# A change to a kernel

A Trainium2 kernel in raw Bass. Each change is traced through the code before it is run; then its result is given, and at the end why.

## The inputs

From the reference program:

~~~python
D_MODEL = 1024
BATCH = 1
SEQ = 256
DEPTH = 1
ATT_HEADS = 8
HEAD_DIM = 64
ATT_WIDTH = ATT_HEADS * HEAD_DIM
MOBA_BLOCK = 256
MOBA_TOPK = 3
MOBA_QCHUNK = 32
REL_BUCKETS = 32
REL_MAX_DIST = 128
SSM_WIDTH = D_MODEL // 2
SSM_GROUP = 16
SSM_GROUPS = SSM_WIDTH // SSM_GROUP
SSM_STATE = 64
DT_MIN = 1e-3
DT_MAX = 1e-1
N_BRANCH = 2
IN_WIDTH = 3 * ATT_WIDTH + SSM_WIDTH + N_BRANCH * D_MODEL
N_EXPERTS = 32
TOP_K = 4
D_FF = D_MODEL
SWIGLU_ALPHA = 1.702
SWIGLU_LIMIT = 7.0
MOE_BLOCK = 256
RMS_EPS = 1e-6
N_MOD = 6
kernel_name = "hybrid_s5_moba_moe_adaln_block"
_drawn_inputs = setup_inputs
def setup_inputs(seed: int = 0) -> dict:
    key = jax.random.key(seed)
    ks = iter(jax.random.split(key, 32))
    f32 = jnp.float32
    L, D, G, P, C = DEPTH, D_MODEL, SSM_GROUPS, SSM_STATE, SSM_GROUP
    def nrm(shape, scale):
        return jax.random.normal(next(ks), shape, f32) * scale
    return {
        "x": nrm((BATCH, SEQ, D), 1.0),
        "c": nrm((BATCH, D), 1.0),
        "rel_bias": nrm((REL_BUCKETS, ATT_HEADS), 0.5),
        "w_ada": nrm((L, D, N_MOD * D), 0.5 * D ** -0.5),
        "b_ada": nrm((L, N_MOD * D), 0.02),
        "g_pre_mix": 1.0 + nrm((L, D), 0.05),
        "g_post_mix": 1.0 + nrm((L, D), 0.05),
        "g_pre_ffn": 1.0 + nrm((L, D), 0.05),
        "g_post_ffn": 1.0 + nrm((L, D), 0.05),
        "w_in": nrm((L, D, IN_WIDTH), D ** -0.5),
        "ssm_a_re": -0.5 + nrm((L, G, P), 0.01),
        "ssm_a_im": math.pi * jnp.arange(P, dtype=f32)[None, None, :] + nrm((L, G, P), 0.01),
        "ssm_log_dt": jax.random.uniform(next(ks), (L, G), f32,
                                         minval=math.log(DT_MIN), maxval=math.log(DT_MAX)),
        "ssm_b_re": nrm((L, G, P, C), (2 * C) ** -0.5),
        "ssm_b_im": nrm((L, G, P, C), (2 * C) ** -0.5),
        "ssm_c_re": nrm((L, G, C, P), (2 * P) ** -0.5 * 4.0),
        "ssm_c_im": nrm((L, G, C, P), (2 * P) ** -0.5 * 4.0),
        "ssm_d": nrm((L, SSM_WIDTH), 1.0),
        "w_glu": nrm((L, SSM_WIDTH, 2 * SSM_WIDTH), SSM_WIDTH ** -0.5),
        "w_ssm_out": nrm((L, SSM_WIDTH, D), SSM_WIDTH ** -0.5),
        "w_att_out": nrm((L, ATT_WIDTH, D), ATT_WIDTH ** -0.5),
        "w_out": nrm((L, D, D), D ** -0.5),
        "w_router": nrm((L, D, N_EXPERTS), D ** -0.5),
        "b_router": nrm((L, N_EXPERTS), 0.01),
        "w_exp_in": nrm((L, N_EXPERTS, D, 2 * D_FF), D ** -0.5),
        "b_exp_in": nrm((L, N_EXPERTS, 2 * D_FF), 0.01),
        "w_exp_out": nrm((L, N_EXPERTS, D_FF, D), D_FF ** -0.5),
        "b_exp_out": nrm((L, N_EXPERTS, D), 0.01),
    }
def setup_inputs(seed=0):
    import zlib
    import numpy as np
    out = dict(_drawn_inputs(seed))
    spreads = {}
    factors = {'g_post_ffn': 4.236,
     'ssm_a_re': 6.972,
     'b_router': 4.014,
     'b_exp_in': 8.0,
     'b_exp_out': 8.0}
    for name, (base, spread) in spreads.items():
        noise = np.random.default_rng([zlib.crc32(name.encode()), seed]).standard_normal(out[name].shape)
        drawn = base * np.exp(spread * noise) if base else spread * noise
        out[name] = __import__('jax').numpy.asarray(drawn.astype(out[name].dtype))
    for name, factor in factors.items():
        out[name] = (out[name] * factor).astype(out[name].dtype)
    return out
~~~

## The kernel

This version passes the check below. Parts that the changes do not touch are left out, as marked.

~~~python
from contextlib import ExitStack
import math
import numpy as np
import concourse.bass as bass
from concourse import mybir
F32 = mybir.dt.float32
F32R = mybir.dt.float32r
I32 = mybir.dt.int32
U32 = mybir.dt.uint32
ALU = mybir.AluOpType
ACT = mybir.ActivationFunctionType
AX = mybir.AxisListType.X
P = 128
D = 1024
T = 256
TT = T // P
KD = D // P
HEADS, HD = 8, 64
AW = HEADS * HD
SW = D // 2
KS = SW // P
GROUPS, GC, GP = 32, 16, 64
ST = GROUPS * GP // P
BUCKETS, MAX_DIST = 32, 128
NE, TOPK, FF = 32, 4, 1024
CAP = {"B": P, "H": P // 2, "Q": P // 4}
UNIT = P // 2
LIMIT, ALPHA = 7.0, 1.702
EPS = 1e-6
MASKED = -1.0e30
NOWHERE = 1000.0
GELU_C = math.sqrt(2.0 / math.pi)
ROUND = 12582912.0
C_ID, C_ONE, C_TRI, C_IOTA = 0, P, 2 * P, 3 * P
C_EVEN = 4 * P
C_ODD = C_EVEN + 1
C_KEY = C_ODD + 1
C_KEYC = C_KEY + NE
C_E = C_KEYC + 1
C_RANK = C_E + 1
C_HALF = C_RANK + NE
C_DIAG = C_HALF + P
C_HOT = C_DIAG + NE
N_HOT = 2 * T - 1
C_QUART = C_HOT + N_HOT
C_N = C_QUART + 2 * P
MIX = ["sc1a", "sc1b", "sh1a", "sh1b", "u", "gt1a", "q", "gt1b", "k", "sh2a", "v", "sh2b", "ga0", "ga1",
       "sc2a", "gs0", "sc2b", "gs1", "gt2a", "glu", "gt2b", "ao", "so", "wo0", "wo1"]
ADA = ["sc1a", "sc1b", "sh1a", "sh1b", "gt1a", "gt1b", "sh2a", "sh2b", "sc2a", "sc2b", "gt2a", "gt2b"]
ADA_BANK = [4, 5, 4, 5, 3, 3, 3, 3, 0, 1, 0, 1]
SPLIT_ADA = 4
ADA_HEAD = {1: 8, 2: 9, 4: 10, 5: 11}
ADA_ROW = {n: 2 * ["sh1", "sc1", "gt1", "sh2", "sc2", "gt2"].index(n[:3]) + (n[3] == "b") for n in ADA}
MIX_SLOTS = 4
PW = 4096
GATHERS = ["B", "QQHH", "HHH", "QBQ", "HHH", "QBQ", "HHH", "QBQ", "HHH", "QBQ", "HQQ"]
KIND = "".join(GATHERS)
FIRST_OF = [sum(map(len, GATHERS[:g])) for g in range(len(GATHERS) + 1)]
GROUP_OF = [g for g, kinds in enumerate(GATHERS) for _ in kinds]
assert len(KIND) == NE and KIND[0] == "B"
WIDTH = [sum(CAP[k] for k in kinds) for kinds in GATHERS]
COLUMN = [sum(CAP[KIND[q]] for q in range(FIRST_OF[GROUP_OF[p]], FIRST_OF[GROUP_OF[p] + 1])
              if "BHQ".index(KIND[q]) < "BHQ".index(KIND[p]) or (KIND[q] == KIND[p] and q < p)) for p in range(NE)]
XE_W = max(WIDTH)
BY_SIZE = [p for kind in "BHQ" for p in range(NE) if KIND[p] == kind]
N_BIG, N_HALF = KIND.count("B"), KIND.count("H")
SLOTS = 14
SLOT_W = 2048
SLOT_AT = [8, 9, 10, 11, 2, 3, 4, 5, 6, 7, 0, 1, 12, 13]
def parts(g):
    n = 512 // WIDTH[g]
    return [(g, k, n) for k in range(0, KD, n)]
ROUNDS = parts(0)
FIRST_ROUNDS = len(ROUNDS)
ROUNDS_AT = {p: [] for p in range(NE)}
# ... lines 76 to 80 left out
THROUGH = [sum(r[0] <= g for r in ROUNDS) for g in range(len(GATHERS))]
CHUNK = [sum(2 if q == "B" else 1 for q in KIND[:p]) for p in range(NE + 1)]
LOADS = [(0, "in", k) for k in range(8)] + [(0, "out", k) for k in range(4)] + [(1, "in", k) for k in range(8)]
# ... lines 84 to 86 left out
LOAD = {what: n for n, what in enumerate(LOADS)}
PASSES = -(-(T - CAP["Q"]) // UNIT)
FILLS = []
# ... lines 90 to 97 left out
FILL = {(name, b): f for f, (name, b, _) in enumerate(FILLS)}
def used_up(n):
    return 1 + max(f for f, (name, _, _) in enumerate(FILLS) if name == MIX[n])
def emptied(f):
    who = FILLS[f][2]
    return who, sum(x[2] == who for x in FILLS[:f + 1])
# ... lines 104 to 134 left out
    def __init__(self, eng, sem):
        self.eng, self.sem, self.n, self.at = eng, sem, 0, 0
    def do(self, ins):
        ins.then_inc(self.sem, 1)
        self.n += 1
    def settle(self):
        self.eng.wait_ge(self.sem, self.at + self.n)
def build(nc, x, c, rel_bias, w_ada, b_ada, g_pre_mix, g_post_mix, g_pre_ffn, g_post_ffn, w_in,
# ... lines 143 to 146 left out
    with ctx:
        def sb(name, shape, dt=F32):
            return ctx.enter_context(nc.sbuf_tensor(name, shape, dt))
        def sem(name):
            return ctx.enter_context(nc.semaphore(name))
# ... lines 152 to 161 left out
        with ExitStack() as mixer:
            ring = mixer.enter_context(nc.sbuf_tensor("ring", [P, MIX_SLOTS + 2, PW], F32))
            work = mixer.enter_context(nc.sbuf_tensor("work", [P, 19712], F32))
        ring_w = sb("ring_w", [P, SLOTS, SLOT_W])
        sb("gap0", [P, SLOT_W])
        xe = sb("xe", [P, 2, KD, XE_W])
        aT = sb("aT", [P, 4, 4, P])
        pickT = sb("pickT", [P, 2, T])
        sel = sb("sel", [P, 2, 2 * P], F32R)
# ... lines 171 to 177 left out
        b1_hl = sb("b1_hl", [P, D], F32R)
        quart = sb("quart", [P, 2 * P])
        psum = ctx.enter_context(nc.psum_tensor("psum", [P, 8, 512], F32))
        bank = [psum[:, i, :] for i in range(8)]
        bu_re, bu_im = psum[:, 0:2, 0:T], psum[:, 0:2, T:2 * T]
        at = [0]
        def carve(n):
            at[0] += n
            assert at[0] <= 19712
            return work[:, at[0] - n:at[0]]
        ident = cst[:, C_ID:C_ID + P]
        ones = cst[:, C_ONE:C_ONE + P]
# ... lines 190 to 216 left out
        BT = btct[:, 0:1024].rearrange("p (r j s) -> p r j s", r=2, j=4)
        CT = btct[:, 1024:2048].rearrange("p (r j s) -> p r j s", r=2, j=4)
# ... lines 219 to 246 left out
        def routing(n):
            ro[0] += n
            assert ro[0] <= 2048
            return route[:, ro[0] - n:ro[0]]
# ... lines 251 to 267 left out
        def little(n):
            sm[0] += n
            assert sm[0] <= 832
            return small[:, sm[0] - n:sm[0]]
# ... lines 272 to 278 left out
        lam, theta, rho, ec, es, zre, zim, m1, m2, m3, m4 = (little(16) for _ in range(11))
# ... lines 280 to 288 left out
        key_col, rank, over = little(1), little(1), little(1)
# ... lines 290 to 308 left out
        v_step, g_step = sem("v_step"), sem("g_step")
# ... lines 310 to 326 left out
        rg_ready, rg_turned, rgT_ready, pos_ready = sem("rg_ready"), sem("rg_turned"), sem("rgT_ready"), sem("pos_ready")
        order_done, order_ready, perm_done = sem("order_done"), sem("order_ready"), sem("perm_done")
        perm_read = sem("perm_read")
        over_ready, over_done = sem("over_ready"), sem("over_done")
        b1_hi_ready, b1_ready = sem("b1_hi_ready"), sem("b1_ready")
        pick_ready, pick_g_ready, sel_ready = sem("pick_ready"), sem("pick_g_ready"), sem("sel_ready")
        gathered, xe_in, pick_turned, pickT_ready = sem("gathered"), sem("xe_in"), sem("pick_turned"), sem("pickT_ready")
        up_done, g_ready, u_ready, gate_th, act_ready = (
            sem("up_done"), sem("g_ready"), sem("u_ready"), sem("gate_th"), sem("act_ready"))
# ... lines 336 to 341 left out
        def broadcast(vec, n0, n1):
            return vec[0:1, n0:n1].broadcast_to([P, n1 - n0])
        def moe_source(e, which, k):
            if which == "in":
                return w_exp_in[0][e, k * P:(k + 2) * P, :].rearrange("o (p j) n -> (o p) (j n)", j=2)
            return w_exp_out[0][e, 2 * k * P:2 * (k + 1) * P, :].rearrange("o (p j) n -> (o p) (j n)", j=2)
        def slot_w(s):
            return ring_w[:, SLOT_AT[s], :]
        def arrivals(n):
            s = n % SLOTS
            return 16 * sum(m % SLOTS == s and not (LOADS[m][1] == "in" and LOADS[m][2] % 2) for m in range(n + 1))
        def freed(n):
            p, which, k = LOADS[n]
            if (which, k) == ("out", 3):
                return y_ready, p + 1
            s = n % SLOTS
            return w_free[s], sum(m % SLOTS == s and LOADS[m][1:] != ("out", 3) for m in range(n + 1))
        def is_big(p):
            return KIND[p] == "B"
        def act_width(p):
            return 256 if KIND[p] == "Q" else 512
        def acc(a, n):
            return bank[4 + n][:, a * 256:(a + 1) * 256]
        def by_tile(v):
            return v.rearrange("p (m t) -> p m t", m=2)
        def unit(eng, steps):
            steps.do(eng.tensor_tensor(n1, e_re, e_re, ALU.mult))
            steps.do(eng.tensor_tensor(n2, e_im, e_im, ALU.mult))
            steps.settle()
            steps.do(eng.tensor_tensor(n1, n1, n2, ALU.add))
            steps.settle()
            steps.do(eng.tensor_scalar(n1, n1, -0.5, 1.5, ALU.mult, ALU.add))
            steps.settle()
            steps.do(eng.tensor_tensor(e_re, e_re, n1, ALU.mult))
            steps.do(eng.tensor_tensor(e_im, e_im, n1, ALU.mult))
            steps.settle()
        def double(eng, steps, n, tiles):
            def over_t(v):
                v = v[:, tiles]
                return v.rearrange("p (s o) -> p s o", o=1).broadcast_to([P, tiles.stop - tiles.start, n])
# ... lines 382 to 392 left out
        def level(eng, steps, n):
            unit(eng, steps)
            double(eng, steps, n, slice(0, ST))
            steps.do(eng.tensor_tensor(n1, e_re, e_re, ALU.mult))
            steps.do(eng.tensor_tensor(n2, e_im, e_im, ALU.mult))
            steps.settle()
            steps.do(eng.tensor_tensor(e_im, e_re, e_im, ALU.mult))
            steps.settle()
            steps.do(eng.tensor_scalar(e_im, e_im, 2.0, None, ALU.mult))
            steps.do(eng.tensor_tensor(e_re, n1, n2, ALU.subtract))
            steps.settle()
        def slot(s, k):
            return ring[:, s, :].rearrange("p (k n) -> p k n", k=k)
        block = ctx.enter_context(nc.Block())
        @block.sync
        def _(sp):
# ... lines 409 to 431 left out
            for n, name in enumerate(MIX):
# ... lines 433 to 440 left out
                if n >= MIX_SLOTS:
                    before = MIX[n - MIX_SLOTS]
                    if before in ADA:
                        m = ADA.index(before)
                        sp.wait_ge(ada_done if m < SPLIT_ADA else ada_summed, m + 1)
                    else:
                        sp.wait_ge(fill_done, used_up(n - MIX_SLOTS))
# ... lines 448 to 500 left out
        def _(pool):
            G = Steps(pool, g_step)
            gtt = pool.tensor_tensor
            def gchain(ins):
                G.do(ins)
                G.settle()
# ... lines 507 to 510 left out
            def root(n, bias):
                gchain(pool.tensor_scalar(ms[:, n:n + 1], ss[:, n:n + 1], 1.0 / D, bias, ALU.mult, ALU.add))
                gtt(rstd[:, n:n + 1], ms[:, n:n + 1], nhalf[:, 0:1], ALU.pow).then_inc(rstd_ready, 1)
# ... lines 514 to 527 left out
            def bias_matrix(h):
                if h >= 2:
                    pool.wait_ge(logits_ready, h - 1)
                else:
                    pool.wait_ge(vcol_ready, 1)
                for a, (lo, hi) in enumerate(((0, P), (P, 3 * P))):
                    src = bass.AP(tensor=bias_rows.tensor, offset=h * P * 512 + T - 1 - a * P,
                                  ap=[[511, P], [1, hi - lo]])
                    pool.dma_start(bias_m[h % 2][:, lo:hi], src).then_inc(bias_in[h % 2], 16)
# ... lines 537 to 583 left out
            for h in range(2):
                low = slice((2 * h + 1) * NE, (2 * h + 2) * NE)
                gtt(b1_hl[low, :], b1_raw[low, :], b1_hl[low, :].bitcast(F32), ALU.subtract).then_inc(b1_ready, 1)
            pool.wait_ge(b1_ready, 2)
            for n in range(TT):
# ... lines 589 to 591 left out
        def _(pe):
            def arrive(name):
                n = MIX.index(name)
                pe.wait_ge(slot_in[n % MIX_SLOTS], 16 * (n // MIX_SLOTS + 1))
                return n % MIX_SLOTS
            def free_bank(f):
                if f >= 2:
                    who, count = emptied(f - 2)
                    pe.wait_ge(emptied_sem[who], count)
                return bank[4 + f % 2]
# ... lines 602 to 609 left out
            def ada(n):
# ... lines 611 to 621 left out
                pe.wait_ge(ada_summed, n + 1)
                pe.matmul(bank[ADA_BANK[n]], ones, ada_acc[:, n % 2, :], start=n >= SPLIT_ADA, stop=True).then_inc(ada_done, 1)
            def features(name, b, k_n, rhs, between=None):
                s = MIX.index(name) % MIX_SLOTS
# ... lines 626 to 636 left out
            def tokens(name, a, lhs):
                s = MIX.index(name) % MIX_SLOTS
                f = FILL[(name, a)]
                out_b = free_bank(f)
                w = slot(s, 8)
                for k in range(KD):
                    mm = pe.matmul(out_b[:, :], lhs[:, k, a * P:(a + 1) * P], w[:, k, :],
                                   start=k == 0, stop=k == KD - 1)
                mm.then_inc(fill_done, 1)
# ... lines 646 to 718 left out
            def scores(h):
                if h >= 2:
                    pe.wait_ge(pT_ready, h - 1)
                if h == 0:
                    pe.wait_ge(act_emptied, emptied(FILL[("v", 1)])[1])
                r = 64 * (h % 2)
                o = bank[6 + h % 2]
                for a in range(TT):
                    mm = pe.matmul(o[:, a * P:a * P + (a + 1) * P], qT[r:r + 64, h // 2, a * P:(a + 1) * P],
                                   kT[r:r + 64, h // 2, 0:(a + 1) * P], start=True, stop=True,
                                   tile_position=(r, 0))
                mm.then_inc(s_done, 1)
            scores(0)
            scores(1)
            def values(h):
                pe.wait_ge(pT_ready, h + 1)
                if h % 2 == 0 and h >= 2:
                    pe.wait_ge(att_ready, h // 2)
                if h == 0:
                    pe.wait_ge(ada_emptied, 8)
                r = 64 * (h % 2)
                o = bank[3][r:r + 64, 0:T]
                pe.matmul(o, vv[:, 0, h * HD:(h + 1) * HD], pt_m[h % 2][:, 0:T], start=True, stop=False,
                          tile_position=(0, r))
                pe.matmul(o[:, P:T], vv[:, 1, h * HD:(h + 1) * HD], pt_m[h % 2][:, T:3 * P],
                          start=False, stop=True, tile_position=(0, r)).then_inc(pv_done, 1)
            for h in range(HEADS):
                if 0 < h < HEADS - 1:
# ... lines 747 to 784 left out
            def turn_h2(a):
                pe.wait_ge(normed, TT + a + 1)
                for n in range(2):
                    if a:
                        pe.wait_ge(rT_ready, n + 1)
                    for k in range(4):
                        mm = pe.transpose(bank[6 + n][:, k * P:(k + 1) * P],
                                          h2[:, a, (4 * n + k) * P:(4 * n + k + 1) * P], ident)
                    mm.then_inc(h_turned, 1)
            def logits(a):
                pe.wait_ge(rT_ready, 2 * a + 2)
                for k in range(KD):
                    pe.matmul(bank[a][:, 0:NE], rT[:, k, a * P:(a + 1) * P], wr[:, k, :], start=k == 0, stop=False)
                pe.matmul(bank[a][:, 0:NE], ones[0:1, :], br[:, :], start=False, stop=True).then_inc(logit_done, 1)
            pe.wait_ge(ada_emptied, len(ADA))
            pe.wait_ge(moe_in, 128)
# ... lines 801 to 805 left out
            pe.matmul(bank[3][:, 0:NE], tri, msk[:, 0, :], start=True, stop=True)
            pe.matmul(bank[3][:, NE:2 * NE], ones, msk[:, 0, :], start=True, stop=False)
            pe.matmul(bank[3][:, NE:2 * NE], tri, msk[:, 1, :], start=False, stop=True)
            pe.matmul(bank[3][:, 2 * NE:3 * NE], ones, msk[:, 0, :], start=True, stop=False)
            pe.matmul(bank[3][:, 2 * NE:3 * NE], ones, msk[:, 1, :], start=False, stop=True).then_inc(rank_done, 1)
            def h2_part(a, k):
                first = 2 * P * (k // 2) + k % 2
                return h2[:, a, first:2 * P * (k // 2 + 1):2]
            def gather(n, out_b):
                g, k0, k_n = ROUNDS[n]
                pe.wait_ge(pick_ready, g + 1)
                w = WIDTH[g]
                for j in range(k_n):
                    k = k0 + j
                    for a in range(TT):
                        mm = pe.matmul(out_b[:, j * w:(j + 1) * w], h2_part(a, k), pick[:, g % 2, a, 0:w],
                                       start=a == 0, stop=a == TT - 1)
                mm.then_inc(gathered, 1)
            pe.wait_ge(rg_ready, 1)
            for a in range(TT):
                mm = pe.transpose(bank[2][0:2 * NE, a * P:(a + 1) * P], rg[:, a, :], ident)
            mm.then_inc(rg_turned, 1)
            for n in range(FIRST_ROUNDS):
                gather(n, bank[4 + n])
            pe.wait_ge(pos_ready, 1)
            pe.matmul(bank[1][0:1, 2 * NE:3 * NE], cst[0:NE, C_E:C_E + 1], pos[0:NE, :], start=True, stop=True
                      ).then_inc(order_done, 1)
            pe.wait_ge(rgT_ready, 1)
            pe.wait_ge(order_ready, 1)
            for a in range(TT):
                pe.matmul(bank[0][:, a * NE:(a + 1) * NE], rgT[0:NE, a * P:(a + 1) * P], pos[0:NE, :],
                          start=True, stop=True)
            for a in range(TT):
                mm = pe.matmul(bank[1][:, a * NE:(a + 1) * NE], rgT[NE:2 * NE, a * P:(a + 1) * P], pos[NE:2 * NE, :],
                               start=True, stop=True)
            mm.then_inc(perm_done, 1)
            pe.wait_ge(over_ready, 1)
            pe.matmul(bank[2][0:1, 0:2], over, ones[:, 0:2], start=True, stop=True).then_inc(over_done, 1)
            def begin_sums():
                for a in range(TT):
                    for n in range(4):
                        pe.matmul(acc(a, n), rgT[NE:2 * NE, a * P:(a + 1) * P], b2all[:, 256 * n:256 * n + 256],
                                  start=a == 0, stop=False, skip_group_check=True)
            left = [None]
            def shared_bank(copied, count):
                if left[0]:
                    pe.wait_ge(*left[0])
                left[0] = (copied, count)
                return bank[3]
            def arrived(p, which, k):
                n = LOAD[(p, which, k)]
                led = k - k % 2 if which == "in" else k
                pe.wait_ge(w_in_sem[LOAD[(p, which, led)] % SLOTS], arrivals(LOAD[(p, which, led)]))
                return slot_w(n % SLOTS), w_free[n % SLOTS]
            def up(p, h):
                c = CHUNK[p] + h
                if c:
                    pe.wait_ge(u_ready, c)
                if p > 1:
                    pe.wait_ge(y_copied, p - 1)
                if c == 0:
                    pe.wait_ge(perm_read, 1)
                g = GROUP_OF[p]
                pe.wait_ge(xe_in, THROUGH[g])
                rows = xe[:, g % 2, :, COLUMN[p]:COLUMN[p] + CAP[KIND[p]]]
                for k in range(8):
                    w, free = arrived(p, "in", k)
                    for b in range(2):
                        if is_big(p):
                            mm = pe.matmul(bank[b], rows[:, k, :], w[:, FF * b + 512 * h:FF * b + 512 * h + 512],
                                           start=k == 0, stop=False, skip_group_check=True)
                        elif KIND[p] == "H":
                            for n in range(2):
                                mm = pe.matmul(bank[b][64 * n:64 * n + 64, :], rows[:, k, :],
                                               w[:, FF * b + 512 * n:FF * b + 512 * n + 512], start=k == 0, stop=False,
                                               tile_position=(0, 64 * n), skip_group_check=True)
                        else:
                            for n in range(4):
                                mm = pe.matmul(bank[0][32 * n:32 * n + 32, 256 * b:256 * b + 256], rows[:, k, :],
                                               w[:, FF * b + 256 * n:FF * b + 256 * n + 256], start=k == 0 and b == 0, stop=False,
                                               tile_position=(0, 32 * n), skip_group_check=True)
                    if h == 1 or not is_big(p):
                        mm.then_inc(free, 1)
                pe.wait_ge(sel_ready, p + 1)
                for b in range(2):
                    if KIND[p] == "Q":
                        for i in range(2):
                            mm = pe.matmul(bank[0][:, 256 * b:256 * b + 256], sel[:, p % 2, i * P:(i + 1) * P],
                                           b1_hl[:, 512 * b + 256 * i:512 * b + 256 * i + 256], start=False, stop=i == 1,
                                           skip_group_check=True)
                    else:
                        half = slice(64 * h, 64 * h + 64) if is_big(p) else slice(0, P)
                        mm = pe.matmul(bank[b], sel[half, p % 2, 0:P], b1_hl[half, 512 * b:512 * b + 512],
                                       start=False, stop=True, skip_group_check=True)
                mm.then_inc(up_done, 1)
            def turn_act(p, h):
                c = CHUNK[p] + h
                out_b = shared_bank(aT_ready, c + 1)
                pe.wait_ge(act_ready, c + 1)
                for s in range(act_width(p) // 256):
                    for j in range(2):
                        q = 2 * s + j
                        mm = pe.transpose(out_b[:, q * P:(q + 1) * P], act_t[:, c % 2, 256 * s + j:256 * s + 256:2], ident)
                mm.then_inc(act_turned, 1)
            def down(p, s):
                c = CHUNK[p] + (s // 2 if is_big(p) else 0)
                if s == 0:
                    if p:
                        pe.wait_ge(y_copied, p)
                    if is_big(p):
                        pe.wait_ge(u_ready, CHUNK[p + 1] + 1)
                if s % 2 == 0:
                    pe.wait_ge(aT_ready, c + 1)
                w, free = arrived(p, "out", s)
                for j in range(2):
                    first, last = s == 0 and j == 0, s == 3 and j == 1
                    if KIND[p] == "Q":
                        for n in range(4):
                            mm = pe.matmul(bank[2][32 * n:32 * n + 32, 0:256], aT[:, c % 4, j, 32 * s:32 * s + 32],
                                           w[:, D * j + 256 * n:D * j + 256 * n + 256], start=first, stop=last,
                                           tile_position=(0, 32 * n), skip_group_check=True)
                        continue
                    lhs = aT[:, c % 4, 2 * (s % 2) + j, :]
                    for n in range(2):
                        rhs = w[:, D * j + 512 * n:D * j + 512 * n + 512]
                        if is_big(p):
                            mm = pe.matmul(bank[(2, 0)[n]], lhs, rhs, start=first, stop=last, skip_group_check=True)
                        else:
                            mm = pe.matmul(bank[2][64 * n:64 * n + 64, :], lhs[:, 64 * (s // 2):64 * (s // 2) + 64], rhs,
                                           start=first, stop=last, tile_position=(0, 64 * n), skip_group_check=True)
                if s == 3:
                    mm.then_inc(y_ready, 1)
                else:
                    mm.then_inc(free, 1)
            def turn_pick(p):
                out_b = shared_bank(pickT_ready, p + 1)
                pe.wait_ge(pick_g_ready, p + 1)
                for a in range(TT):
                    mm = pe.transpose(out_b[:, a * P:(a + 1) * P], pick_g[:, a, :], ident)
                mm.then_inc(pick_turned, 1)
            def combine(p):
                pe.wait_ge(pickT_ready, p + 1)
                pe.wait_ge(y_copied, p + 1)
                c = CHUNK[p]
                for a in range(TT):
                    turned = pickT[:, p % 2, a * P:(a + 1) * P]
                    for n in range(4):
                        if is_big(p):
                            mm = pe.matmul(acc(a, n), turned, y_out[:, (c + n // 2) % 4, 256 * (n % 2):256 * (n % 2) + 256],
                                           start=False, stop=p == NE - 1, skip_group_check=True)
                        elif KIND[p] == "H":
                            m = 2 * (n % 2) + n // 2
                            rows = slice(64 * (n % 2), 64 * (n % 2) + 64)
                            mm = pe.matmul(acc(a, m), turned[rows], y_out[rows, c % 4, 256 * (m % 2):256 * (m % 2) + 256],
                                           start=False, stop=p == NE - 1, tile_position=(rows.start, 0), skip_group_check=True)
                        else:
                            rows = slice(32 * n, 32 * n + 32)
                            mm = pe.matmul(acc(a, n), turned[rows], y_out[rows, c % 4, 0:256],
                                           start=False, stop=p == NE - 1, tile_position=(rows.start, 0), skip_group_check=True)
                if p == NE - 1:
                    mm.then_inc(acc_ready, 1)
            gathers = iter(range(FIRST_ROUNDS, len(ROUNDS)))
            pe.wait_ge(b1_ready, 2)
            for p in range(NE):
                up(p, 0)
                if p == 0:
                    begin_sums()
                if p and is_big(p - 1):
                    turn_act(p - 1, 1)
                for s in range(4):
                    if p:
                        down(p - 1, s)
                    if s < len(ROUNDS_AT[p]):
                        n = next(gathers)
                        gather(n, shared_bank(xe_in, n + 1))
                    if s == max(2, len(ROUNDS_AT[p]) - 1):
                        turn_pick(p)
                turn_act(p, 0)
                if is_big(p):
                    up(p, 1)
                if p:
                    combine(p - 1)
            for s in range(4):
                down(NE - 1, s)
            combine(NE - 1)
            pe.wait_ge(route_ready, 1)
            more = pe.value_load(flag[0:1, 0:1], min_val=0, max_val=1)
            with pe.If(more > 0):
                with pe.Fori(0, PASSES * NE) as f:
                    pe.wait_ge(x_pick, f + 1)
                    for k in range(8):
                        for a in range(TT):
                            pe.matmul(bank[3][:, k * 64:k * 64 + 64], h2_part(a, k), pick[:, 0, a, 0:64],
                                      start=a == 0, stop=a == TT - 1)
                    for a in range(TT):
                        mm = pe.transpose(bank[2][:, a * P:(a + 1) * P], pick_g[:, a, :], ident)
                    mm.then_inc(x_gathered, 1)
                    pe.wait_ge(x_in_place, f + 1)
                    for s in range(8):
                        led = s - s % 2
                        last = max(n for n in range(len(LOADS)) if n % SLOTS == led)
                        pe.wait_ge(w_in_sem[led], f * 16 + arrivals(last) + 16)
                        for b in range(2):
                            for n in range(2):
                                pe.matmul(bank[b][64 * n:64 * n + 64, :], xe[:, 0, s, 0:64],
                                          slot_w(s)[:, FF * b + 512 * n:FF * b + 512 * n + 512], start=s == 0, stop=False,
                                          tile_position=(0, 64 * n), skip_group_check=True)
                    for b in range(2):
                        mm = pe.matmul(bank[b], sel[:, 0, 0:P], b1_hl[:, 512 * b:512 * b + 512], start=False, stop=True,
                                       skip_group_check=True)
                    mm.then_inc(x_up, 1)
                    pe.wait_ge(x_act, f + 1)
# ... lines 1018 to 1023 left out
                    for s in range(4):
                        last = max(n for n in range(len(LOADS)) if n % SLOTS == 8 + s)
                        pe.wait_ge(w_in_sem[8 + s], f * 16 + arrivals(last) + 16)
                        for j in range(2):
                            for n in range(2):
                                mm = pe.matmul(bank[2][64 * n:64 * n + 64, :],
                                               aT[:, 0, 2 * (s % 2) + j, 64 * (s // 2):64 * (s // 2) + 64],
                                               slot_w(8 + s)[:, D * j + 512 * n:D * j + 512 * n + 512],
                                               start=s == 0 and j == 0, stop=s == 3 and j == 1, tile_position=(0, 64 * n),
                                               skip_group_check=True)
                    mm.then_inc(x_y, 1)
                    pe.wait_ge(x_copied, f + 1)
# ... lines 1036 to 1043 left out
        def _(act):
# ... lines 1045 to 1075 left out
            def empty(name, b, dst, func=ACT.Copy, scale=1.0):
                f = FILL[(name, b)]
                act.wait_ge(fill_done, f + 1)
                act.activation(dst, bank[4 + f % 2][:, :], func, scale=scale).then_inc(act_emptied, 1)
            def two(view, b):
                return view[:, 2 * b:2 * b + 2, :].rearrange("p k t -> p (k t)")
# ... lines 1082 to 1091 left out
            def pair_out(j):
                act.wait_ge(pv_done, 2 * j + 2)
                act.activation(attT[:, j, :], bank[3][:, 0:T], ACT.Copy).then_inc(att_ready, 1)
# ... lines 1095 to 1121 left out
            def square_x1(n):
                act.wait_ge(x1_ready, n + 1)
                act.activation(junk, xs[:, n, :], ACT.Square, accum_out=ss[:, n:n + 1]).then_inc(x1_squares, 1)
                act.wait_ge(x1_squares, n + 1)
# ... lines 1126 to 1137 left out
            def turned(a):
                for n in range(2):
                    act.wait_ge(h_turned, 4 + 2 * a + n + 1)
                    act.activation(rT[:, 4 * n:4 * n + 4, a * P:(a + 1) * P],
                                   bank[6 + n].rearrange("p (k t) -> p k t", k=4), ACT.Copy).then_inc(rT_ready, 1)
# ... lines 1143 to 1148 left out
            act.wait_ge(logit_done, 2)
            act.activation(b1_hl[:, :], b1_raw[:, :], ACT.Copy).then_inc(b1_hi_ready, 1)
            for a in range(TT):
                act.wait_ge(top_ready, a + 1)
# ... lines 1153 to 1156 left out
            def rows_in(n, in_b):
                act.wait_ge(gathered, n + 1)
                g, k0, k_n = ROUNDS[n]
                act.activation(xe[:, g % 2, k0:k0 + k_n, 0:WIDTH[g]],
                               in_b[:, 0:k_n * WIDTH[g]].rearrange("p (k s) -> p k s", k=k_n), ACT.Copy).then_inc(xe_in, 1)
            def gate_tanh(p, h):
                act.wait_ge(g_ready, CHUNK[p] + h + 1)
                w = act_width(p)
                act.activation(th_c[:, 0:w], g_c[:, 0:w], ACT.Tanh, scale=ALPHA / 2).then_inc(gate_th, 1)
            def act_in(p, h):
                c = CHUNK[p] + h
                act.wait_ge(act_turned, c + 1)
                w = act_width(p)
                act.activation(aT[:, c % 4, :, :].rearrange("p q s -> p (q s)")[:, 0:w], bank[3][:, 0:w], ACT.Copy
                               ).then_inc(aT_ready, 1)
            def pick_in(p):
                act.wait_ge(pick_turned, p + 1)
                act.activation(pickT[:, p % 2, :], bank[3][:, 0:T], ACT.Copy).then_inc(pickT_ready, 1)
            def y_in(p):
                act.wait_ge(y_ready, p + 1)
                for n in range(2 if is_big(p) else 1):
                    w = act_width(p)
                    last = act.activation(y_out[:, (CHUNK[p] + n) % 4, 0:w], bank[(2, 0)[n]][:, 0:w], ACT.Copy)
                last.then_inc(y_copied, 1)
# ... lines 1181 to 1215 left out
        def _(dve):
            V = Steps(dve, v_step)
            tt, ts, stt = dve.tensor_tensor, dve.tensor_scalar, dve.scalar_tensor_tensor
            def chain(ins):
                V.do(ins)
                V.settle()
# ... lines 1222 to 1240 left out
            for cc in (6.28125, c2, rest - c2):
                chain(stt(theta, m1, -cc, theta, ALU.mult, ALU.add))
            ts(theta, theta, 3.1415925, -3.1415925, ALU.min, ALU.max).then_inc(theta_ready, 1)
            dve.wait_ge(sine_ready, 3)
            chain(tt(ec, ec, ec, ALU.mult))
# ... lines 1246 to 1266 left out
            def over_c(v):
                return v.rearrange("p (s o) -> p s o", o=1).broadcast_to([P, ST, GC])
# ... lines 1269 to 1297 left out
            def empty_ada(n):
                name = ADA[n]
                src = bank[ADA_BANK[n]]
                dve.wait_ge(ada_done, n + 1)
                v = slice(512 * (name[3] == "b"), 512 * (name[3] == "b") + 512)
                if name[:2] == "sh":
                    dve.tensor_copy(row_b[:, v], src).then_inc(ada_emptied, 1)
                    return
                row, g_in = {"sc1": (row_a, g_pre_in), "gt1": (row_g, g_mix_in), "sc2": (row_a, g_ffn_in),
                             "gt2": (row_g2, g_post_in)}[name[:3]]
                dve.wait_ge(g_in, 16)
                stt(row[:, v], src, 1.0 if name[:2] == "sc" else 0.0, row[:, v], ALU.add, ALU.mult).then_inc(ada_emptied, 1)
            sum_ada(0)
            sum_ada(1)
# ... lines 1312 to 1319 left out
            dve.wait_ge(scaled, 1)
            def shift(half):
                dve.wait_ge(ada_done, 3 + half)
                v = slice(512 * half, 512 * half + 512)
                V.do(tt(xs[:, 0, v], xs[:, 0, v], bank[4 + half], ALU.add))
                tt(xs[:, 1, v], xs[:, 1, v], bank[4 + half], ALU.add).then_inc(normed, 1)
            shift(0)
            sum_ada(3)
# ... lines 1328 to 1338 left out
            def skip(j):
                dve.wait_ge(y_done, 2 * j + 2)
                stt(uT[:, j, :], uT[:, j, :], dcol[:, j:j + 1], bank[2][:, 0:T],
                    ALU.mult, ALU.add).then_inc(y_read, 1)
# ... lines 1343 to 1376 left out
            def gelu():
                skip(3)
                dve.wait_ge(y_read, 4)
                chain(tt(gt_, yv, yv, ALU.mult))
                chain(ts(gt_, gt_, 0.044715, 1.0, ALU.mult, ALU.add))
                tt(gt_, gt_, yv, ALU.mult).then_inc(gelu_in, 1)
            def head(h):
# ... lines 1384 to 1391 left out
                chain(dve.reduce_max(m1[:, 1:2], lo[:, P:3 * P], AX))
                ts(mx, m1[:, 0:2], -1.0, None, ALU.mult).then_inc(max_ready, 1)
                dve.wait_ge(exp_done, 2 * h + 2)
                chain(dve.reciprocal(m2[:, 0:2], sums))
# ... lines 1396 to 1431 left out
            def largest(a):
                dve.wait_ge(logit_done, a + 1)
                chain(dve.tensor_copy(lgr[:, a, :], bank[a][:, 0:NE]))
                chain(dve.max(top[:, a, :], lgr[:, a, :]))
                V.do(dve.max_index(idx[:, a, :], top[:, a, :], lgr[:, a, :]))
                ts(ms2[:, a:a + 1], top[:, a, 0:1], -1.0, None, ALU.mult).then_inc(top_ready, 1)
# ... lines 1438 to 1442 left out
            def by_choice(v):
                return v[:, :, 0:TOPK].rearrange("p a (j o) -> p a j o", o=1).broadcast_to([P, TT, TOPK, NE])
# ... lines 1445 to 1464 left out
            def picked():
                V.settle()
                dve.sem_inc(pick_ready, 1)
# ... lines 1468 to 1474 left out
            chain(dve.tensor_reduce(rank, key_cmp, AX, ALU.add))
            ts(pos, cst[:, C_RANK:C_RANK + NE], rank, None, ALU.is_equal).then_inc(pos_ready, 1)
            chain(tt(key_col, key_col, cst[:, C_KEYC:C_KEYC + 1], ALU.subtract))
            V.do(ts(over, rank, N_BIG - 0.5, -64.0 * (CAP["B"] - CAP["H"]), ALU.is_gt, ALU.mult))
            chain(ts(key_cmp[:, 0:1], rank, N_BIG + N_HALF - 0.5, -64.0 * (CAP["H"] - CAP["Q"]), ALU.is_gt, ALU.mult))
            chain(ts(over, over, key_cmp[:, 0:1], 64.0 * CAP["B"], ALU.add, ALU.add))
            tt(over, key_col, over, ALU.is_gt).then_inc(over_ready, 1)
            dve.wait_ge(order_done, 1)
            dve.tensor_copy(order[:, :].rearrange("o (r e) -> o r e", r=PASSES),
# ... lines 1484 to 1488 left out
            V.settle()
            dve.sem_inc(perm_read, 1)
            def spread(v, n):
                return v.rearrange("p (o s) -> p o s", o=1).broadcast_to([P, n, v.shape[1]])
            def pick_rows(g):
                if g >= 2:
                    dve.wait_ge(gathered, THROUGH[g - 2])
                for kind in "BHQ":
                    places = [p for p in range(FIRST_OF[g], FIRST_OF[g + 1]) if KIND[p] == kind]
                    if not places:
                        continue
                    n, cap, col = len(places), CAP[kind], COLUMN[places[0]]
                    step = places[1] - places[0] if n > 1 else 1
                    assert places == list(range(places[0], places[0] + n * step, step))
                    for a in range(TT):
# ... lines 1504 to 1508 left out
            def pick_gates(p):
                if p:
                    dve.wait_ge(pick_turned, p)
                for a in range(TT):
                    row, gate = rowp[:, a, p:p + 1], gatp[:, a, p:p + 1]
                    cap = CAP[KIND[p]]
                    last = ts(pick_g[:, a, :].rearrange("p (o s) -> p o s", s=cap), spread(iota[:, 0:cap], P // cap), row, gate,
                              ALU.is_equal, ALU.mult)
                    if a == 0:
                        V.do(last)
                last.then_inc(pick_g_ready, 1)
            def select(p):
                if p >= 2:
                    dve.wait_ge(up_done, CHUNK[p - 1])
                mask = {"B": ones, "H": cst[:, C_HALF:C_HALF + P], "Q": quart[:, :]}[KIND[p]]
                ts(sel[:, p % 2, 0:mask.shape[1]], mask, pos[:, p:p + 1], None, ALU.mult).then_inc(sel_ready, 1)
            def chunk(p, h):
                c = CHUNK[p] + h
                dve.wait_ge(up_done, c + 1)
                if c:
                    dve.wait_ge(act_ready, c)
                w = act_width(p)
                g, u, th = g_c[:, 0:w], u_c[:, 0:w], th_c[:, 0:w]
                ts(g, bank[0][:, 0:w], LIMIT, None, ALU.min).then_inc(g_ready, 1)
                ts(u, bank[0][:, 256:512] if KIND[p] == "Q" else bank[1], LIMIT, -LIMIT, ALU.min, ALU.max).then_inc(u_ready, 1)
                dve.wait_ge(g_ready, c + 1)
                dve.wait_ge(u_ready, c + 1)
                chain(stt(u, u, 1.0, g, ALU.add, ALU.mult))
                dve.wait_ge(gate_th, c + 1)
                if c >= 2:
                    dve.wait_ge(act_turned, c - 1)
                stt(act_t[:, c % 2, 0:w], th, 1.0, u, ALU.add, ALU.mult).then_inc(act_ready, 1)
            dve.wait_ge(over_done, 1)
            chain(ts(m1[0:1, 0:1], bank[2][0:1, 0:1], 0.5, None, ALU.is_gt))
            dve.tensor_copy(flag[0:1, 0:1], m1[0:1, 0:1]).then_inc(route_ready, 1)
            pick_gates(0)
            select(0)
            for p in range(NE):
                if p in FIRST_OF and GROUP_OF[p] + 1 < len(GATHERS):
                    pick_rows(GROUP_OF[p] + 1)
                if p:
                    pick_gates(p)
                if p + 1 < NE:
                    select(p + 1)
                chunk(p, 0)
                if is_big(p):
                    chunk(p, 1)
            dve.wait_ge(route_ready, 1)
            more = dve.value_load(flag[0:1, 0:1], min_val=0, max_val=1)
            with dve.If(more > 0):
                dve.wait_ge(acc_ready, 1)
                for n in range(PASSES):
                    for p in range(NE):
                        shift = CAP[KIND[p]] + n * UNIT
                        q = n * NE + p
                        V.do(ts(rowx[:, :, q:q + 1], rowp[:, :, p:p + 1], -float(shift), None, ALU.add))
# ... lines 1565 to 1568 left out
                with dve.Fori(0, PASSES * NE) as f:
                    dve.wait_ge(x_done, f + 1)
                    for a in range(TT):
                        row = rowx[:, a, bass.ds(f, 1)]
                        ts(pick[:, 0, a, 0:UNIT], iota[:, 0:UNIT], row, None, ALU.is_equal)
                        ts(pick_g[:, a, :].rearrange("p (o s) -> p o s", o=2), spread(iota[:, 0:UNIT], 2), row,
                           gatx[:, a, bass.ds(f, 1)], ALU.is_equal, ALU.mult)
                    ts(sel[:, 0, 0:P], cst[:, C_HALF:C_HALF + P], posx[:, bass.ds(f, 1)], None, ALU.mult).then_inc(x_pick, 1)
                    dve.wait_ge(x_up, f + 1)
                    ts(g_c, bank[0], LIMIT, None, ALU.min).then_inc(x_g, 1)
                    ts(u_c, bank[1], LIMIT, -LIMIT, ALU.min, ALU.max).then_inc(x_u, 1)
                    dve.wait_ge(x_u, 2 * f + 1)
                    stt(u_c, u_c, 1.0, g_c, ALU.add, ALU.mult).then_inc(x_u, 1)
# ... lines 1582 to 1595 left out
_INS = ["x", "c", "rel_bias", "w_ada", "b_ada", "g_pre_mix", "g_post_mix", "g_pre_ffn", "g_post_ffn", "w_in",
        "ssm_a_re", "ssm_a_im", "ssm_log_dt", "ssm_b_re", "ssm_b_im", "ssm_c_re", "ssm_c_im", "ssm_d", "w_glu",
        "w_ssm_out", "w_att_out", "w_out", "w_router", "b_router", "w_exp_in", "b_exp_in", "w_exp_out", "b_exp_out"]
def kernel(**inputs):
# ... lines 1600 to 1603 left out
    for name in _INS:
        a = np.ascontiguousarray(inputs[name])
        arrays[f"in_{name}"] = a
        args.append(nc.dram_tensor(f"in_{name}", a.shape, mybir.dt.from_np(a.dtype), kind="ExternalInput").ap())
    arrays["in_const"] = constants()
    args.append(nc.dram_tensor("in_const", (P, C_N), F32, kind="ExternalInput").ap())
    args.append(nc.dram_tensor("bias_line", (HEADS, N_HOT), F32, kind="Internal").ap())
    args.append(nc.dram_tensor("bias_rows", (HEADS, P, 512), F32, kind="Internal").ap())
    args.append(nc.dram_tensor("out_0", (1, T, D), F32, kind="ExternalOutput").ap())
# ... lines 1613 to 1616 left out
~~~

## The check

Each version is built for the chip and then run in the instruction-level simulator with its race detector on. The run must end, and the outputs must be finite and agree with the reference within bounds. A version can fail by a data race, a semaphore race, a deadlock, NaN or inf, wrong values, a read of memory that it has not written, or a refusal by the build. The simulator fills memory that was never written with NaN and refuses most reads of bytes that still belong to an earlier tile.

## Change 1, to the kernel above

~~~diff
--- before.py
+++ after.py
@@ -840,7 +840,7 @@
                                start=True, stop=True)
             mm.then_inc(perm_done, 1)
             pe.wait_ge(over_ready, 1)
-            pe.matmul(bank[2][0:1, 0:2], over, ones[:, 0:2], start=True, stop=True).then_inc(over_done, 1)
+            pe.matmul(bank[6][0:1, 0:2], over, ones[:, 0:2], start=True, stop=True).then_inc(over_done, 1)
             def begin_sums():
                 for a in range(TT):
                     for n in range(4):
@@ -863,8 +863,6 @@
                     pe.wait_ge(u_ready, c)
                 if p > 1:
                     pe.wait_ge(y_copied, p - 1)
-                if c == 0:
-                    pe.wait_ge(perm_read, 1)
                 g = GROUP_OF[p]
                 pe.wait_ge(xe_in, THROUGH[g])
                 rows = xe[:, g % 2, :, COLUMN[p]:COLUMN[p] + CAP[KIND[p]]]
@@ -898,6 +896,25 @@
                         mm = pe.matmul(bank[b], sel[half, p % 2, 0:P], b1_hl[half, 512 * b:512 * b + 512],
                                        start=False, stop=True, skip_group_check=True)
                 mm.then_inc(up_done, 1)
+            def up_first():
+                pe.wait_ge(perm_read, 1)
+                pe.wait_ge(xe_in, THROUGH[0])
+                pe.wait_ge(pos_ready, 1)
+                for k in range(8):
+                    w, free = arrived(0, "in", k)
+                    for h in range(2):
+                        for b in range(2):
+                            mm = pe.matmul(bank[2 * h + b], xe[:, 0, k, 0:P], w[:, FF * b + 512 * h:FF * b + 512 * h + 512],
+                                           start=k == 0, stop=False, skip_group_check=True)
+                    mm.then_inc(free, 1)
+                pe.wait_ge(sel_ready, 1)
+                for h in range(2):
+                    half = slice(64 * h, 64 * h + 64)
+                    for b in range(2):
+                        mm = pe.matmul(bank[2 * h + b], sel[half, 0, 0:P], b1_hl[half, 512 * b:512 * b + 512],
+                                       start=False, stop=True, skip_group_check=True)
+                    mm.then_inc(up_done, 1)
+                left[0] = (u_ready, 2)
             def turn_act(p, h):
                 c = CHUNK[p] + h
                 out_b = shared_bank(aT_ready, c + 1)
@@ -967,9 +984,11 @@
             gathers = iter(range(FIRST_ROUNDS, len(ROUNDS)))
             pe.wait_ge(b1_ready, 2)
             for p in range(NE):
-                up(p, 0)
                 if p == 0:
+                    up_first()
                     begin_sums()
+                else:
+                    up(p, 0)
                 if p and is_big(p - 1):
                     turn_act(p - 1, 1)
                 for s in range(4):
@@ -981,7 +1000,7 @@
                     if s == max(2, len(ROUNDS_AT[p]) - 1):
                         turn_pick(p)
                 turn_act(p, 0)
-                if is_big(p):
+                if is_big(p) and p:
                     up(p, 1)
                 if p:
                     combine(p - 1)
@@ -1528,9 +1547,10 @@
                 if c:
                     dve.wait_ge(act_ready, c)
                 w = act_width(p)
+                gate, upper = (bank[2], bank[3]) if c == 1 else (bank[0], bank[1])
                 g, u, th = g_c[:, 0:w], u_c[:, 0:w], th_c[:, 0:w]
-                ts(g, bank[0][:, 0:w], LIMIT, None, ALU.min).then_inc(g_ready, 1)
-                ts(u, bank[0][:, 256:512] if KIND[p] == "Q" else bank[1], LIMIT, -LIMIT, ALU.min, ALU.max).then_inc(u_ready, 1)
+                ts(g, gate[:, 0:w], LIMIT, None, ALU.min).then_inc(g_ready, 1)
+                ts(u, bank[0][:, 256:512] if KIND[p] == "Q" else upper, LIMIT, -LIMIT, ALU.min, ALU.max).then_inc(u_ready, 1)
                 dve.wait_ge(g_ready, c + 1)
                 dve.wait_ge(u_ready, c + 1)
                 chain(stt(u, u, 1.0, g, ALU.add, ALU.mult))
@@ -1539,7 +1559,7 @@
                     dve.wait_ge(act_turned, c - 1)
                 stt(act_t[:, c % 2, 0:w], th, 1.0, u, ALU.add, ALU.mult).then_inc(act_ready, 1)
             dve.wait_ge(over_done, 1)
-            chain(ts(m1[0:1, 0:1], bank[2][0:1, 0:1], 0.5, None, ALU.is_gt))
+            chain(ts(m1[0:1, 0:1], bank[6][0:1, 0:1], 0.5, None, ALU.is_gt))
             dve.tensor_copy(flag[0:1, 0:1], m1[0:1, 0:1]).then_inc(route_ready, 1)
             pick_gates(0)
             select(0)
~~~

### Trace

1. The diff, hunk by hunk.
 - Hunk 1: the `over` matmul writes `bank[6][0:1, 0:2]`, formerly bank 2.
 - Hunk 2: `up` loses its `c == 0` wait on `perm_read`.
 - Hunk 3: new `up_first` fills banks 0 to 3 for both halves of place 0. It touches `xe`, the weight slots, `w_free`, `sel`, `b1_hl`, `up_done`, and sets `left[0] = (u_ready, 2)`.
 - Hunk 4: place 0 calls `up_first()` and then `begin_sums()`; other places call `up(p, 0)`.
 - Hunk 5: `up(p, 1)` is skipped for p = 0.
 - Hunk 6: DVE `chunk` reads banks 2 and 3 when c == 1.
 - Hunk 7: DVE reads the flag from bank 6.

2. Bank 6 before the new write. `turn_h2` fills banks 6 and 7, and ACT's `turned(a)` reads them and raises `rT_ready`. `logits(1)` waits `rT_ready` at 2*1+2 = 4, so both banks have been read for both token tiles. The first-round gathers use `bank[4 + n]`. `WIDTH[0]` is 128, so `parts(0)` has k_n = 4 and two rounds, in banks 4 and 5. Nothing printed has bank 6 pending when the `over` matmul runs.

3. Can `begin_sums` overwrite bank 6 while DVE reads the flag? It writes `acc(0, 2)` in bank 6. DVE runs `chain(ts(m1..., bank[6]...))`, and `chain` settles, so that read is complete before DVE goes on to `select(0)`, which raises `sel_ready` to 1. PE's `up_first` has `pe.wait_ge(sel_ready, 1)` ahead of `begin_sums`. The read is closed by that line. The accumulate bits are also fine: the Trainium skill's PSUM page says a first matmul clears its bank's bits over the quadrants it writes. `acc(0, n)` with start clears the whole of each bank, and `acc(1, n)` then overwrites the clear columns.

4. Banks 0 and 1 in `up_first`. Permutation and order results are read by DVE before `V.settle()` and `sem_inc(perm_read, 1)`. The first line of `up_first` waits for `perm_read`, so the wait removed from `up` has moved here. Only c = 0 used it, and `up(0, 0)` is no longer called.

5. Banks 2 and 3 in `up_first`. Bank 2 held the transposed `rg`; PE already waited `rgT_ready`. The flag is no longer there. Bank 3 held the rank matmuls. Its DVE results feed the picks and `rank`, and `rank` feeds `pos` through the settled chain. The new wait on `pos_ready` and the wait on `perm_read`, raised later after a settle, cover those readers. The PE writers of both banks are earlier on PE's queue, where the Trainium skill's TensorE page gives matmuls start and completion in program order.

6. Accumulation groups. For k = 0, each of four banks gets one full 512-column matmul with start. For k = 1 to 7 they accumulate. The bias matmul then adds and stops. Bank 2h+b pairs with weight columns `FF*b + 512*h`, and the bias uses `half` = 64h to 64h+64 and columns 512b to 512b+512, the same products as `up(0, h)`. `COLUMN[0]` is 0 and `CAP["B"]` is 128, so `xe[:, 0, k, 0:P]` is the old `rows`. Do row tiles collide? The half-K bias matmuls at h = 0 write banks 0 and 1, those at h = 1 write banks 2 and 3. The two row halves never share a bank.

7. Weights. `arrived(0, "in", k)` waits on the leading load of each pair. The free increment is once per k, after both halves have read the slot, with mm the h = 1, b = 1 matmul. Formerly it was once per k in `up(0, 1)`. The totals seen by `freed` are unchanged: one use per slot for k = 0 to 7.

8. `up_done` and DVE. `up_done` goes to 1 on the last h = 0 bias matmul and to 2 on the last h = 1. Chunk 0 waits 1 and reads banks 0 and 1. Chunk 1 waits 2, plus `act_ready` at 1, and reads banks 2 and 3 with w = 512. `CHUNK[0] + 1` is the only chunk numbered 1, and place 1 starts at chunk 2, so `c == 1` picks exactly the right one. `g_c` and `u_c` are reused only after `act_ready` 1, by which time the tanh and the final stt of chunk 0 are complete.

9. Bank 3's next writer on PE. Group 1 is `QQHH`, width 32+32+64+64 = 192, k_n = 2, four rounds, n = 2 to 5. Group 1 is needed by `up(1, 0)` through `xe_in` at THROUGH[1] = 6, so those gathers must issue in place 0's loop. The first calls `shared_bank(xe_in, 3)`, which now waits `u_ready` at 2. That increment is on chunk 1's read of bank 3. The overwrite is closed.

10. Can that wait lock? `u_ready` 2 needs DVE through chunk 0, which needs `gate_th` 1 from ACT. DVE's earlier work, `pick_rows(1)` and `select(1)`, needs nothing from the new gather. ACT's `gate_tanh(0, 0)` needs only `g_ready` 1. The question is whether ACT issues it before `rows_in(2, ...)`, which waits `gathered` 3. If `rows_in` came first, PE would wait on DVE, DVE on ACT and ACT on PE. ACT's main loop is in the lines left out (1181 to 1215), so the order is not shown. Chunk 1's `u_ready` does not itself need `gate_th` 2, which narrows the dependency to the first tanh. No printed line shows a cycle.

11. The rest of place 0. After four gathers, `turn_pick(0)` waits `xe_in` 6, and `turn_act(0, 0)` waits `pickT_ready` 1 and `act_ready` 1. Both are reachable. Skipping `up(0, 1)` removes nothing DVE needs, since `up_done` is already 2.

12. Place 1. `up(1, 0)` has c = 2 and waits `u_ready` 2, so chunk 0's read of bank 0 is complete before it writes there. `turn_act(0, 1)` waits `aT_ready` 1, then `act_ready` 2. `down(0, 0)` is big and waits `u_ready` `CHUNK[1] + 1` = 3, before writing bank 2 and bank 0. DVE's `g` read of bank 2 for chunk 1 is ahead of that: chunk 1 waits `g_ready` 2 before going on to chunk 2. Chunk 2's read of bank 0 is covered by `u_ready` 3 too: its `g` read precedes the `u` read on DVE's strict FIFO, as in every big place's old use.

13. Last trips and `select`. `select(2)` waits `up_done` at `CHUNK[1]` = 2, met early, and overwrites `sel[:, 0]` only after both bias groups of place 0 have completed. For p = 31 the code is unchanged. The extra passes use banks 0 to 3 only after all places.

14. Weighing. The riskiest data access is chunk 1's read of banks 2 and 3 beside later gathers and `down(0, ...)`, closed by `left[0] = (u_ready, 2)` and the `u_ready` 3 wait. The bank 6 flag read is closed by `sel_ready` 1. The only remaining doubt is the unseen ACT order in step 10, a possible deadlock. The forecast is that this version passes.

Verdict before the run: it passes the check (chance of passing: 84 in 100).

### Result

The version passed the check. It also gave the right result on a Trainium2 chip.

## Why change 1 passed

A near version failed with a data race:

~~~text
PsumBankConflict: PSUM bank conflict (core 0): PE WRITE(psum) and the earlier DVE READ(psum) both use PSUM bank 2, partitions 0-31, and nothing orders them: the earlier instruction is DVE instruction #400 and engine PE is only synchronized with DVE instructions through #399.
Prior Instruction I-8442 : DVE TensorScalarPtr wait:S[over_done]>=1 out=[dt.float32@small_set+180:[[832, 1], [1, 1]]] in=[dt.float32@psum_set+1024:[[4096, 1], [1, 1]], 0.5] op0=AluOpType.is_gt reverse0=False op1=AluOpType.bypass reverse1=False apply_transpose=False is_tensor_scalar_addr=False is_scalar_tensor_tensor=False is_tensor_tensor_scan=False negate_second_output=False  update:S[v_step]++1
[cut]
~~~

From that version to this one:

~~~diff
--- before.py
+++ after.py
@@ -841,5 +841,5 @@
             mm.then_inc(perm_done, 1)
             pe.wait_ge(over_ready, 1)
-            pe.matmul(bank[2][0:1, 0:2], over, ones[:, 0:2], start=True, stop=True).then_inc(over_done, 1)
+            pe.matmul(bank[6][0:1, 0:2], over, ones[:, 0:2], start=True, stop=True).then_inc(over_done, 1)
             def begin_sums():
                 for a in range(TT):
@@ -1560,5 +1560,5 @@
                 stt(act_t[:, c % 2, 0:w], th, 1.0, u, ALU.add, ALU.mult).then_inc(act_ready, 1)
             dve.wait_ge(over_done, 1)
-            chain(ts(m1[0:1, 0:1], bank[2][0:1, 0:1], 0.5, None, ALU.is_gt))
+            chain(ts(m1[0:1, 0:1], bank[6][0:1, 0:1], 0.5, None, ALU.is_gt))
             dve.tensor_copy(flag[0:1, 0:1], m1[0:1, 0:1]).then_inc(route_ready, 1)
             pick_gates(0)
~~~

The easiest break was the one-element overflow flag. PE writes it, and DVE reads it after `over_done`. `up_first` waits for `perm_read`, `xe_in` and `pos_ready`, then at k = 0, h = 1, b = 0 starts a matmul on `bank[2]`. None of those waits covers the DVE flag read, which comes after `perm_read` on DVE's queue.

The near version kept the flag in `bank[2]`, and the message names exactly that pair of engines: a PE write against DVE instruction #400, the `is_gt` that waits `over_done`, with PE synchronized only through #399.

This version puts the flag in `bank[6]`, which `up_first` never writes. The next printed writer of that bank is `acc(0, 2)` in `begin_sums`, after `up_first`. By then PE has passed `pe.wait_ge(sel_ready, 1)`. DVE raises that in `select(0)`, after `chain(ts(m1[0:1, 0:1], bank[6][0:1, 0:1], ...))` has settled, so the read is complete.

The deciding rule is in the message and in the Trainium skill's PSUM page: two engines on one bank and quadrant need an order between them. The original kernel also had the flag in `bank[2]`; there `up(0, 0)` wrote only banks 0 and 1, and the first later writer of bank 2, `down(0, 0)`, waited for `u_ready`.

The trace in hindsight. The forecast was right. Step 3 decided it, tracing the flag read through the settled `chain` and `sel_ready` 1 to `begin_sums`; step 5 noted that the flag is no longer in bank 2. Step 10 left ACT's order open because its main loop is not printed; the pass settles that this version does not deadlock. Step 5's account of bank 3's readers rested partly on left-out lines. The weighing put the chunk 1 reads first, although the near version failed on the flag bank.

To carry over. When a matmul group is moved earlier or spread over more PSUM banks, list every small result still parked in those banks. For each, find the wait on the writing engine that follows its last read.
